# A change to a kernel

A Trainium2 kernel in Tile. Each change is traced through the code before it is run; then its result is given, and at the end why.

## The inputs

From the reference program:

~~~python
D_MODEL = 1024
BATCH = 1
SEQ = 256
DEPTH = 2
HEAD_DIM = 64
N_HEADS_SB = 8
N_HEADS_NSA = 8
NSA_KV_GROUPS = 2
NSA_HPG = N_HEADS_NSA // NSA_KV_GROUPS
W_SB = N_HEADS_SB * HEAD_DIM
W_NSA = N_HEADS_NSA * HEAD_DIM
CMP_BLOCK = 32
CMP_STRIDE = 16
CMP_HIDDEN = 256
SLC_BLOCK = 64
N_SELECT = 16
WINDOW = 512
Q_BLOCK = 128
REL_BUCKETS = 32
REL_MAX_DIST = 128
D_FF_DENSE = 2816
N_EXPERTS = 8
TOP_K = 2
D_FF_EXPERT = 3584
MOE_ROW_BLOCK = 256
NORM_EPS = 1e-6
FORCED_BLOCK_SCORE = 1e4
N_DENSE_LAYERS = (DEPTH + 1) // 2
N_MOE_LAYERS = DEPTH // 2
OFF_SB_Q = 0
OFF_SB_K = OFF_SB_Q + W_SB
OFF_SB_V = OFF_SB_K + W_SB
OFF_NSA_Q = OFF_SB_V + W_SB
OFF_NSA_KV = OFF_NSA_Q + W_NSA
OFF_NSA_GATE = OFF_NSA_KV + 3 * 2 * NSA_KV_GROUPS * HEAD_DIM
IN_COLS = OFF_NSA_GATE + 3 * N_HEADS_NSA
kernel_name = "hybrid_sb_nsa_moe_block"
_drawn_inputs = setup_inputs
def setup_inputs(seed: int = 0) -> dict:
    key = jax.random.key(seed)
    ks = iter(jax.random.split(key, 32))
    D, dh = D_MODEL, HEAD_DIM
    def nrm(shape, scale):
        return jax.random.normal(next(ks), shape, jnp.float32) * scale
    def gain(shape):
        return 1.0 + nrm(shape, 0.02)
    return {
        "x": nrm((BATCH, SEQ, D), 1.0),
        "c": nrm((BATCH, D), 1.0),
        "rel_table": nrm((REL_BUCKETS, N_HEADS_NSA), 0.2),
        "w_ada": nrm((DEPTH, D, 6 * D), 0.5 * D ** -0.5),
        "b_ada": nrm((DEPTH, 6 * D), 0.01),
        "g_pre_mix": gain((DEPTH, D)),
        "g_post_mix": gain((DEPTH, D)),
        "g_pre_ffn": gain((DEPTH, D)),
        "g_post_ffn": gain((DEPTH, D)),
        "w_in": nrm((DEPTH, D, IN_COLS), D ** -0.5),
        "w_out": nrm((DEPTH, W_SB + W_NSA, D), (W_SB + W_NSA) ** -0.5),
        "g_sb": gain((DEPTH, W_SB)),
        "g_nsa": gain((DEPTH, W_NSA)),
        "cmp_pos_k": nrm((DEPTH, CMP_BLOCK, dh), 0.5),
        "cmp_w1_k": nrm((DEPTH, CMP_BLOCK * dh, CMP_HIDDEN), (CMP_BLOCK * dh) ** -0.5),
        "cmp_w2_k": nrm((DEPTH, CMP_HIDDEN, dh), CMP_HIDDEN ** -0.5),
        "cmp_pos_v": nrm((DEPTH, CMP_BLOCK, dh), 0.5),
        "cmp_w1_v": nrm((DEPTH, CMP_BLOCK * dh, CMP_HIDDEN), (CMP_BLOCK * dh) ** -0.5),
        "cmp_w2_v": nrm((DEPTH, CMP_HIDDEN, dh), CMP_HIDDEN ** -0.5),
        "ffn_w_gate": nrm((N_DENSE_LAYERS, D, D_FF_DENSE), D ** -0.5),
        "ffn_w_up": nrm((N_DENSE_LAYERS, D, D_FF_DENSE), D ** -0.5),
        "ffn_w_down": nrm((N_DENSE_LAYERS, D_FF_DENSE, D), D_FF_DENSE ** -0.5),
        "moe_w_router": nrm((N_MOE_LAYERS, D, N_EXPERTS), D ** -0.5),
        "moe_b_router": nrm((N_MOE_LAYERS, N_EXPERTS), 0.01),
        "moe_w_gate": nrm((N_MOE_LAYERS, N_EXPERTS, D, D_FF_EXPERT), D ** -0.5),
        "moe_w_up": nrm((N_MOE_LAYERS, N_EXPERTS, D, D_FF_EXPERT), D ** -0.5),
        "moe_w_down": nrm((N_MOE_LAYERS, N_EXPERTS, D_FF_EXPERT, D), D_FF_EXPERT ** -0.5),
    }
def setup_inputs(seed=0):
    import zlib
    import numpy as np
    out = dict(_drawn_inputs(seed))
    spreads = {}
    factors = {'g_pre_mix': 3.091,
     'g_post_mix': 2.961,
     'g_post_ffn': 3.378,
     'g_sb': 5.659,
     'g_nsa': 3.492,
     'cmp_pos_k': 2.991}
    for name, (base, spread) in spreads.items():
        noise = np.random.default_rng([zlib.crc32(name.encode()), seed]).standard_normal(out[name].shape)
        drawn = base * np.exp(spread * noise) if base else spread * noise
        out[name] = jnp.asarray(drawn.astype(out[name].dtype))
    for name, factor in factors.items():
        out[name] = (out[name] * factor).astype(out[name].dtype)
    return out
~~~

## The kernel

This version passes the check below. Parts that the changes do not touch are left out, as marked.

~~~python
import math
from contextlib import ExitStack
import numpy as np
import concourse.bass as bass
import concourse.tile as tile
from concourse import mybir
F32 = mybir.dt.float32
F32R = mybir.dt.float32r
BF16 = mybir.dt.bfloat16
I32 = mybir.dt.int32
AF = mybir.ActivationFunctionType
OP = mybir.AluOpType
AX = mybir.AxisListType
PSUM = bass.MemoryType.PSUM
DRAM = bass.MemoryType.DRAM
P = 128
D = 1024
S = 256
L = 2
KT = D // P
FF = 2816
FE = 3584
E = 8
EPS = 1e-6
BIG = 1e30
U = 2048
NCMP = 15
W = 384
SM_C = 0
SM_BADA = 8
SM_G = SM_BADA + 96
SM_GO = SM_G + 64
SM_POS = SM_GO + 16
SM_W2 = SM_POS + 64
SM_WR = SM_W2 + 512
SM_N = SM_WR + 64
G_PRE_MIX, G_POST_MIX, G_PRE_FFN, G_POST_FFN = 0, 16, 32, 48
class Phase:
    def __init__(self, pool, **bufs):
        self.pool, self.bufs = pool, bufs
    def tile(self, shape, dtype, name, tag=None, bufs=1):
        return self.pool.tile(shape, dtype, name=name, tag=tag or name, bufs=self.bufs[tag] if tag else bufs)
class Kernel:
    def __init__(self, tc, ins, out, dbg=None, stop=None):
        self.tc, self.nc, self.ins, self.out = tc, tc.nc, ins, out
        self.dbg = dbg or {}
        self.stop = stop
    def dump(self, name, ap):
        if name in self.dbg:
            self.nc.sync.dma_start(self.dbg[name], ap)
    def run(self):
        tc, nc = self.tc, self.nc
        with ExitStack() as ctx:
            pool = lambda n, b, **k: ctx.enter_context(tc.tile_pool(name=n, bufs=b, **k))
# ... lines 55 to 74 stand in the diff
        tc, nc, const = self.tc, self.nc, self.const
        self.sm = const.tile([P, SM_N], F32, name="sm")
        nc.sync.dma_start(self.sm, self.ins["sm"])
        self.x = const.tile([P, 2, D], F32, name="x")
        nc.sync.dma_start(self.x, self.ins["x"].rearrange("(t p) d -> p t d", p=P))
        oh = st.tile([33, W], F32, name="oh")
        nc.sync.dma_start(oh, self.ins["onehot"])
        tab = st.tile([33, 8], F32, name="tab")
        nc.vector.memset(tab, BIG)
        rel = st.tile([32, 8], F32, name="rel")
        nc.sync.dma_start(rel, self.ins["rel_table"])
        nc.vector.tensor_scalar(tab[0:32], rel, -1.0, None, op0=OP.mult)
        nc.scalar.preload_act_table_set("natural_log_exp_and_others")
        jp = st.tile([P, P], F32, name="jp")
        nc.gpsimd.iota(jp, pattern=[[1, P]], base=0, channel_multiplier=-1, allow_small_or_imprecise_dtypes=True)
        self.ident = const.tile([P, P], F32, name="ident")
        nc.vector.tensor_scalar(self.ident, jp, 0.0, None, op0=OP.is_equal)
# ... lines 92 to 97 left out
        self.before = const.tile([P, P], F32, name="before")
        nc.vector.tensor_scalar(self.before, jp, 0.0, None, op0=OP.is_gt)
        self.one = const.tile([P, P], F32, name="one")
        nc.vector.memset(self.one, 1.0)
        self.slots = const.tile([P, P], F32, name="slots")
        nc.gpsimd.iota(self.slots, pattern=[[1, P]], base=0, channel_multiplier=0, allow_small_or_imprecise_dtypes=True)
        self.tie = const.tile([P, E, E], F32, name="tie")
        nc.gpsimd.iota(self.tie, pattern=[[-1, E], [1, E]], base=0, channel_multiplier=0, allow_small_or_imprecise_dtypes=True)
        nc.vector.tensor_scalar(self.tie, self.tie, 0.0, None, op0=OP.is_lt)
# ... lines 107 to 110 left out
        self.ones = const.tile([P, 1], F32, name="ones")
# ... lines 112 to 114 left out
        self.sel = const.tile([P, 32], F32, name="sel")
# ... lines 116 to 118 left out
        nc.scalar.activation(cc, cc, AF.Exp, scale=-1.0)
        nc.vector.tensor_scalar(cc, cc, 1.0, None, op0=OP.add)
        nc.vector.reciprocal(cc, cc)
        self.cpad = const.tile([P, 8, 32], F32, name="cpad")
        nc.vector.memset(self.cpad, 0.0)
        nc.vector.tensor_mul(self.cpad[:, :, 0], cc, self.sm[:, SM_C:SM_C + 8])
        self.modc = const.tile([P, L, 48], F32, name="modc")
# ... lines 126 to 129 left out
        scr = self.dr.tile([8, P, W], F32, name="scr")
# ... lines 131 to 134 left out
    def bank(self, tag, name):
        return self.psum.tile([P, 512], F32, name=name, tag=tag)
    def load(self, src):
        t = self.raw.tile([P, U], F32, name="raw")
        self.nc.sync.dma_start(t, src)
        return t
    def halves(self, src, k):
        nc = self.nc
        raw = self.load(src)
        for h in range(2):
            w = raw[:, h * (U // 2):(h + 1) * (U // 2)]
            hi = self.hl.tile([P, U // 2], F32R, name="whi")
            lo = self.hl.tile([P, U // 2], F32R, name="wlo")
            nc.scalar.activation(hi, w, AF.Copy)
            nc.vector.tensor_sub(lo, w, hi.bitcast(F32))
            yield h, hi.rearrange("p (k f) -> p k f", k=k), lo.rearrange("p (k f) -> p k f", k=k)
    def mm3(self, out, ahi, alo, bhi, blo, first, last):
        nc = self.nc
# ... lines 153 to 172 stand in the diff
        return self.sm[:, SM_G + which + 8 * l:SM_G + which + 8 * l + 8]
# ... lines 174 to 185 stand in the diff
            self.nc.scalar.preload_act_table_set("natural_log_exp_and_others")
    def norm(self, l, ph, gain, scale_i, shift_i):
        nc = self.nc
        ss = self.small.tile([P, 8], F32, name="ss")
        nc.vector.scalar_tensor_tensor(ss, self.mod(l, scale_i), 1.0, self.gcol(gain, l), op0=OP.add, op1=OP.mult)
        sh = self.mod(l, shift_i)
        xn = []
        for t in range(2):
            ssq = self.small.tile([P, 1], F32, name="ssq")
            scr = self.small.tile([P, D], BF16, name="scr", bufs=1)
            nc.scalar.activation(scr, self.x[:, t], AF.Square, accum_out=ssq)
            r = self.rstd(ssq, D, "rn")
            xt = ph.tile([P, D], F32, name="xn", tag="t4")
            nc.vector.tensor_scalar(xt, self.x[:, t], r, None, op0=OP.mult)
            xn.append(xt)
        def parts():
            for k2 in range(KT // 2):
# ... lines 203 to 207 left out
                hf = ph.tile([P, 2, S], F32, name="hf", tag="t2")
                for a in range(2):
                    k = 2 * k2 + a
                    if a:
                        nc.vector.tensor_scalar(hf[:, a], p[:, a], ss[:, k:k + 1], sh[:, k:k + 1], op0=OP.mult, op1=OP.add)
                    else:
                        nc.scalar.activation(hf[:, a], p[:, a], AF.Identity, scale=ss[:, k:k + 1], bias=sh[:, k:k + 1])
                yield k2, hf
        return xn, parts(), ss, sh
    def norm_parts(self, l, ph, gain, scale_i, shift_i):
        nc = self.nc
        hh = ph.tile([P, KT, S], F32R, name="hh", tag="h8")
        hl = ph.tile([P, KT, S], F32R, name="hlo", tag="h8")
        _, parts, _, _ = self.norm(l, ph, gain, scale_i, shift_i)
        for k2, hf in parts:
            sl = slice(2 * k2, 2 * k2 + 2)
            nc.scalar.activation(hh[:, sl], hf, AF.Copy)
            nc.vector.tensor_sub(hl[:, sl], hf, hh[:, sl].bitcast(F32))
        return hh, hl
    def gate_row(self, l, ph, gate_i, gain):
# ... lines 228 to 258 stand in the diff
        self.dump(f"h{l}", hh.bitcast(F32))
        win = self.ins["w_in"]
        def proj_t(u, name):
            p = self.bank("p", name).rearrange("p (m t) -> p m t", m=2)
            for h, hi, lo in self.halves(win[l * 11 + u], 4):
                for m in range(2):
                    for kk in range(4):
                        k, ms = 4 * h + kk, slice(P * m, P * m + P)
                        self.mm3(p[:, m], hi[:, kk, ms], lo[:, kk, ms], hh[:, k], hl[:, k], m == 0 and k == 0, k == KT - 1)
            return p
        def mm3t(out, k, t, hi, lo, first, last):
            ts = slice(P * t, P * t + P)
            nc.tensor.matmul(out, lhsT=hh[:, k, ts], rhs=hi, start=first, stop=False, skip_group_check=True)
            nc.tensor.matmul(out, lhsT=hh[:, k, ts], rhs=lo, start=False, stop=False, skip_group_check=True)
            nc.tensor.matmul(out, lhsT=hl[:, k, ts], rhs=hi, start=False, stop=last, skip_group_check=True)
        def proj(u, name):
            p = self.bank("p", name).rearrange("p (t f) -> p t f", t=2)
# ... lines 276 to 284 left out
        for kv in range(2):
            pos = self.sm[:, SM_POS + 32 * kv + 16 * l:SM_POS + 32 * kv + 16 * l + 16]
# ... lines 287 to 308 left out
        pg = self.bank("t", "pg")[:, 0:48].rearrange("p (t f) -> p t f", t=2)
        for t in range(2):
            for k in range(KT):
                mm3t(pg[:, t], k, t, grh[:, k], grl[:, k], k == 0, k == KT - 1)
        gt = ph.tile([P, 2, 8, 3], F32, name="gt")
        gf = gt.rearrange("p t h b -> p t (h b)")
        nc.vector.tensor_scalar(gf, pg, -80.0, None, op0=OP.max)
        nc.scalar.activation(gf, gf, AF.Exp, scale=-1.0)
        nc.vector.tensor_scalar(gf, gf, 1.0, None, op0=OP.add)
        nc.vector.reciprocal(gf, gf)
        kcT, vc = self.compress(l, ph, cb)
        on = ph.tile([P, 2, 4, S], F32R, name="on", tag="h8")
        ssn = self.sparse(l, ph, qn, ks, vs, kcT, vc, gt, on)
        self.dump(f"onsa{l}", on[:, 0].bitcast(F32))
        qT = ph.tile([P, 4, S], F32, name="qT", tag="qk")
        kT = ph.tile([P, 4, S], F32, name="kT", tag="qk")
# ... lines 325 to 337 stand in the diff
        gm = self.gate_row(l, ph, 2, G_POST_MIX)
        m = [ph.tile([P, D], F32, name="m", tag="t4") for t in range(2)]
# ... lines 340 to 363 stand in the diff
        kcT = ph.tile([P, NCMP], F32, name="kcT")
        vc = ph.tile([NCMP, 2, 64], F32, name="vc")
        for kv in range(2):
            p = self.bank("s", "cmp1")
            for h in range(2):
                w = self.load(self.ins["cmp_w1"][(2 * l + kv) * 2 + h]).rearrange("p (k f) -> p k f", k=8)
                for k in range(8):
                    g = k % 4
                    nc.tensor.matmul(p[32 * g:32 * g + 32, 0:256], lhsT=cb[:, kv, 8 * h + k, :], rhs=w[:, k],
                                     start=h == 0 and k < 4, stop=h == 1 and k >= 4, skip_group_check=True)
            s = ph.tile([P, 256], F32, name="cs")
            nc.scalar.activation(s, p[:, 0:256], AF.Copy)
            q = self.bank("t", "cmp2")
            for b in range(2):
                nc.tensor.matmul(q[:, 32 * b:32 * b + 32], lhsT=s[:, P * b:P * b + P], rhs=self.sel, start=True, stop=True)
            u = q[:, 0:64]
            a = ph.tile([P, 64], F32, name="ga", bufs=2)
# ... lines 381 to 391 left out
            for g in range(2):
                for b in range(2):
                    ns = slice(15 * g, 15 * g + 15)
# ... lines 395 to 403 left out
    def sparse(self, l, ph, qn, ks, vs, kcT, vc, gt, out):
        nc = self.nc
        ssn = ph.tile([P, 2], F32, name="ssn")
        for t in range(2):
            wd = P * (t + 1)
            ts = slice(P * t, P * t + P)
            po = self.bank("o", "po")
            first = [True, True]
            def pv(g, lhs, rhs, last):
                nc.tensor.matmul(po[64 * g:64 * g + 64, :], lhsT=lhs, rhs=rhs, start=first[g], stop=last,
                                 skip_group_check=True)
# ... lines 415 to 419 left out
            for b in range(2):
# ... lines 421 to 424 left out
                for z0 in range(0, 4, nz):
                    pl = [self.bank("s", "qk").rearrange("p (z s) -> p z s", s=wd) for g in range(2)]
                    for z in range(nz):
                        for g in range(2):
                            gs = slice(64 * g, 64 * g + 64)
                            nc.tensor.matmul(pl[g][:, z], lhsT=qn[gs, z0 + z, ts], rhs=ks[gs, b, 0:wd], start=z == 0, stop=True,
                                             skip_group_check=True)
# ... lines 432 to 459 left out
            pl = [self.bank("s", "qc") for g in range(2)]
# ... lines 461 to 496 left out
            pr = self.bank("t", "ssn")
# ... lines 498 to 501 left out
    def stick(self, l, ph, qT, kT, vv, out):
# ... lines 503 to 505 left out
        for pr in range(4):
            pz = [self.bank("s", "z") for r in range(2)]
            for r in range(2):
                nc.tensor.matmul(pz[r][:, 0:S], lhsT=kT[rs[r], pr, 0:P], rhs=qT[rs[r], pr, :], start=True, stop=False,
                                 skip_group_check=True)
            for r in range(2):
                nc.tensor.matmul(pz[r][:, S:S + P], lhsT=kT[rs[r], pr, P:S], rhs=qT[rs[r], pr, P:S], start=False, stop=False,
                                 skip_group_check=True)
            for r in range(2):
                for o in (0, S):
                    nc.tensor.matmul(pz[r][:, o:o + P], lhsT=self.identb, rhs=self.maskb, start=False, stop=True,
                                     skip_group_check=True)
            po = self.bank("t", "sbo")
            ws = []
            for r in range(2):
# ... lines 521 to 528 left out
                nc.tensor.matmul(pz[r][:, S:S + P], lhsT=self.negtri, rhs=e[:, S:S + P], start=False, stop=True,
                                 skip_group_check=True)
# ... lines 531 to 536 left out
            for r in range(2):
                hs = slice(64 * (2 * pr + r), 64 * (2 * pr + r) + 64)
                nc.tensor.matmul(po[rs[r], P:S], lhsT=vv[:, 1, hs], rhs=ws[r][:, S:S + P], start=False, stop=True,
                                 skip_group_check=True)
            sq = ph.tile([P, S], F32, name="sqs", tag="t2")
            nc.scalar.activation(sq, po[:, 0:S], AF.Square)
            g1 = self.sm[:, SM_GO + 8 * l + pr:SM_GO + 8 * l + pr + 1]
            nc.scalar.activation(out[:, 0, pr], po[:, 0:S], AF.Copy, scale=g1)
            nc.vector.scalar_tensor_tensor(out[:, 1, pr], po[:, 0:S], g1, out[:, 0, pr].bitcast(F32), op0=OP.mult, op1=OP.subtract)
            for t in range(2):
                nc.tensor.matmul(prs[:, 4 * t + pr:4 * t + pr + 1], lhsT=sq[:, P * t:P * t + P], rhs=self.ones, start=True, stop=True)
        sss = ph.tile([P, 2], F32, name="sss")
        nc.vector.tensor_reduce(sss, prs[:, 0:8].rearrange("p (t k) -> p t k", k=4), axis=AX.X, op=OP.add)
        return sss
    def ffn(self, l, ph):
        nc = self.nc
        hh, hl = self.norm_parts(l, ph, G_PRE_FFN, 4, 3)
        self.dump(f"hf{l}", hh.bitcast(F32))
# ... lines 555 to 567 stand in the diff
            for tag, name in (("p", "ffn_gate"), ("s", "ffn_up")):
                p = self.bank(tag, name).rearrange("p (m t) -> p m t", m=2)
                for h, hi, lo in self.halves(self.ins[name][u], 4):
                    for m in range(2):
                        for kk in range(4):
                            k, ms = 4 * h + kk, slice(P * m, P * m + P)
                            self.mm3(p[:, m], hi[:, kk, ms], lo[:, kk, ms], hh[:, k], hl[:, k], m == 0 and k == 0, k == KT - 1)
                pp.append(p)
            if pend:
                down(*pend)
            sg = ph.tile([P, 2, S], F32, name="sg", bufs=2)
            self.last_silu = nc.scalar.activation(sg, pp[0], AF.Silu)
            nc.vector.tensor_mul(sg, sg, pp[1])
            gh = ph.tile([P, 2, S], F32R, name="gh", bufs=2)
            gl = ph.tile([P, 2, S], F32R, name="gl", bufs=2)
# ... lines 583 to 598 stand in the diff
        wr = self.sm[:, SM_WR:SM_WR + 64].rearrange("p (k e) -> p k e", k=8)
        pl = self.bank("o", "logits")
# ... lines 601 to 653 stand in the diff
            nc.scalar.activation(xh[:, t], xn[t], AF.Copy)
            nc.vector.tensor_sub(xl[:, t], xn[t], xh[:, t].bitcast(F32))
        f = ph.tile([P, 2, D], F32, name="f")
        def down(e, c, acc, gh, gl):
            for u in range(2):
                for h, hi, lo in self.halves(self.ins["moe_down"][e, 2 * c + u], 1):
                    k = 2 * u + h
                    for n in range(2):
                        ns = slice(512 * n, 512 * n + 512)
                        self.mm3(acc[n], gh[:, k], gl[:, k], hi[:, 0, ns], lo[:, 0, ns],
                                 c == 0 and k == 0, c == nch - 1 and k == 3)
        def gather(e2):
            pm = ph.tile([P, 2, 2, P], F32R, name="pm", tag="t2")
# ... lines 667 to 673 stand in the diff
                p = self.bank("t", "gather").rearrange("p (a s) -> p a s", a=2)
                xg = ph.tile([P, 2, 2 * P], F32, name="xg", tag="t2")
                for a in range(2):
                    k = 2 * k2 + a
                    for t in range(2):
                        for x in (xh, xl):
                            nc.tensor.matmul(p[:, a], lhsT=x[:, t, P * k:P * k + P], rhs=pm[:, t], start=t == 0 and x is xh,
                                             stop=t == 1 and x is xl, skip_group_check=True)
                    nc.vector.tensor_scalar(xg[:, a], p[:, a], ss[:, k:k + 1], sh[:, k:k + 1], op0=OP.mult, op1=OP.add)
                sl = slice(2 * k2, 2 * k2 + 2)
                nc.scalar.activation(xgh[:, sl], xg, AF.Copy)
                nc.vector.tensor_sub(xgl[:, sl], xg, xgh[:, sl].bitcast(F32))
            p = self.bank("t", "pmT").rearrange("p (a t s) -> p a t s", a=2, t=2)
            for a in range(2):
                for t in range(2):
                    nc.tensor.transpose(p[:, a, t], pm[:, t, a].bitcast(F32), self.ident)
            pmT = ph.tile([P, 2, 2, P], F32R, name="pmTs", bufs=2)
# ... lines 691 to 696 stand in the diff
            if a == 0:
                xgh, xgl, pmT = nxt
            acc = [self.bank("o", "yacc") for n in range(2)]
            pend = None
            for c in range(nch):
                pp = []
                for tag, name in (("p", "moe_gate"), ("s", "moe_up")):
                    p = self.bank(tag, name)
                    for u in range(2):
                        for h, hi, lo in self.halves(self.ins[name][e, 2 * c + u], 2):
                            for kk in range(2):
                                k = 4 * u + 2 * h + kk
                                self.mm3(p, xgh[:, k, es], xgl[:, k, es], hi[:, kk], lo[:, kk], k == 0, k == KT - 1)
                    pp.append(p)
                if pend:
                    down(e, *pend)
                sg = ph.tile([P, 512], F32, name="sg", tag="t2")
                self.last_silu = nc.scalar.activation(sg, pp[0], AF.Silu)
                nc.vector.tensor_mul(sg, sg, pp[1])
                tr = self.bank("t", "gT")
                for j in range(4):
                    nc.tensor.transpose(tr[:, P * j:P * j + P], sg[:, P * j:P * j + P], self.ident)
                gh = ph.tile([P, 4, P], F32R, name="gh", bufs=2)
                gl = ph.tile([P, 4, P], F32R, name="gl", bufs=2)
                trv = tr.rearrange("p (k s) -> p k s", k=4)
                nc.scalar.activation(gh, trv, AF.Copy)
                nc.vector.tensor_sub(gl, trv, gh.bitcast(F32))
                pend = (c, acc, gh, gl)
# ... lines 725 to 731 stand in the diff
            yl = ph.tile([P, D], F32R, name="yl")
            for n in range(2):
                ns = slice(512 * n, 512 * n + 512)
                nc.scalar.activation(yh[:, ns], acc[n], AF.Copy)
                nc.vector.tensor_sub(yl[:, ns], acc[n], yh[:, ns].bitcast(F32))
            for t in range(2):
                for n in range(2):
                    ns = slice(512 * n, 512 * n + 512)
                    p = self.bank("t", "scatter")
                    nc.tensor.matmul(p, lhsT=pmT[:, a, t], rhs=yh[:, ns], start=True, stop=False)
                    nc.tensor.matmul(p, lhsT=pmT[:, a, t], rhs=yl[:, ns], start=False, stop=True)
                    if e == 0:
# ... lines 744 to 756 stand in the diff
            with tc.For_i(0, E, 1) as e:
# ... lines 758 to 764 stand in the diff
                nc.vector.tensor_copy(pmT, pt[:, 0:2 * P].rearrange("p (t s) -> p t s", t=2))
                xg = ov.tile([P, KT, P], F32, name="oxg", tag="t4")
                for h in range(2):
                    p = self.bank("p", "over").rearrange("p (a s) -> p a s", a=4)
                    for a in range(4):
                        k = 4 * h + a
                        for t in range(2):
                            for x in (xh, xl):
                                nc.tensor.matmul(p[:, a], lhsT=x[:, t, P * k:P * k + P].bitcast(F32), rhs=pm[:, t],
                                                 start=t == 0 and x is xh, stop=t == 1 and x is xl)
                        nc.vector.tensor_scalar(xg[:, k], p[:, a], ss[:, k:k + 1], sh[:, k:k + 1], op0=OP.mult, op1=OP.add)
                acc = [self.bank("o", "over") for n in range(2)]
                for c in range(FE // 512):
                    pp = []
                    for name in ("moe_gate", "moe_up"):
                        p = self.bank("p", "over")
# ... lines 781 to 791 left out
                    for j in range(4):
                        nc.tensor.transpose(tr[:, P * j:P * j + P], sg[:, P * j:P * j + P], self.ident)
                    g = ov.tile([P, 4, P], F32, name="og", tag="t2")
                    nc.vector.tensor_copy(g, tr.rearrange("p (k s) -> p k s", k=4))
                    for u in range(2):
                        w = self.load(self.ins["moe_down"][bass.ds(e, 1), 2 * c + u].rearrange("o p f -> (o p) f"))
                        w = w.rearrange("p (k f) -> p k f", k=2)
                        for kk in range(2):
                            for n in range(2):
                                nc.tensor.matmul(acc[n], lhsT=g[:, 2 * u + kk], rhs=w[:, kk, 512 * n:512 * n + 512],
                                                 start=c == 0 and u == 0 and kk == 0,
                                                 stop=c == FE // 512 - 1 and u == 1 and kk == 1)
                y = ov.tile([P, D], F32, name="oy", tag="t4")
                for n in range(2):
                    ns = slice(512 * n, 512 * n + 512)
                    nc.vector.tensor_copy(y[:, ns], acc[n])
                    for t in range(2):
# ... lines 809 to 815 stand in the diff
def t5_bucket(n):
    n = np.maximum(n, 0)
    large = 16 + (np.log(np.maximum(n, 1).astype(np.float32) / 16) / math.log(128 / 16) * 16).astype(np.int32)
    return np.where(n < 16, n, np.minimum(large, 31))
def onehot():
    dist = 255 - np.arange(W)
    oh = np.zeros((33, W), np.float32)
    oh[np.where(dist < 0, 32, t5_bucket(dist)), np.arange(W)] = 1.0
    return oh
def lay_out(inputs):
    a = {k: np.asarray(v) for k, v in inputs.items()}
    o = {"x": a["x"].reshape(S, D), "rel_table": a["rel_table"], "onehot": onehot()}
    def cols(v):
# ... lines 829 to 831 left out
    pos = [a[f"cmp_pos_{n}"].reshape(L, 16, P).transpose(2, 0, 1).reshape(P, -1) for n in "kv"]
# ... lines 833 to 861 left out
def kernel(**inputs):
# ... lines 863 to 865 left out
    arrays, ins = {}, {}
    for name, a in lay_out(inputs).items():
        arrays[f"in_{name}_dram"] = a
        ins[name] = nc.dram_tensor(f"in_{name}_dram", a.shape, mybir.dt.from_np(a.dtype), kind="ExternalInput").ap()
# ... lines 870 to 874 left out
~~~

## The check

Each version is built for the chip and then run in the instruction-level simulator with its race detector on. The run must end, and the outputs must be finite and agree with the reference within bounds. A version can fail by a data race, a semaphore race, a deadlock, NaN or inf, wrong values, a read of memory that it has not written, or a refusal by the build. The simulator fills memory that was never written with NaN and refuses most reads of bytes that still belong to an earlier tile. Tile gives a tile its slot at its first write; tiles of one tag take their slots in the order in which the code first writes them, while other ready work may be reordered; a deadlock over slots is found when the kernel is built.

## Change 1, to the kernel above

~~~diff
--- before.py
+++ after.py
@@ -55,20 +55,19 @@
             self.const = pool("const", 1)
             self.small = pool("small", 2)
             self.raw = pool("raw", 6)
-            self.hl = pool("hl", 3)
+            self.hl = pool("hl", 4)
             self.psum = pool("psum", 2, space=PSUM)
             self.dr = pool("dr", 1, space=DRAM)
             with tc.tile_pool(name="set", bufs=1, reuse_waits="tile") as st:
                 self.setup(st)
-            for c in range(4):
-                self.ada(0, c)
+            self.ada(0, 0, 1, 2, 3)
             for l in range(L):
                 with tc.tile_pool(name=f"mix{l}", bufs=1, reuse_waits="tile") as ph:
                     self.mixer(l, Phase(ph, t4=5, t2=6, qk=4, h8=3))
                 if self.stop == f"mix{l}":
                     return
                 with tc.tile_pool(name=f"ffn{l}", bufs=1, reuse_waits="tile") as ph:
-                    self.moe(l, Phase(ph, t4=2, t2=3)) if l else self.ffn(l, Phase(ph, t4=2, t2=3, h8=2))
+                    self.moe(l, Phase(ph, t4=3, t2=3)) if l else self.ffn(l, Phase(ph, t4=3, t2=3, h8=2))
                 if self.stop == f"ffn{l}":
                     return
     def setup(self, st):
@@ -153,20 +152,27 @@
         nc.tensor.matmul(out, lhsT=ahi, rhs=bhi, start=first, stop=False, skip_group_check=True)
         nc.tensor.matmul(out, lhsT=ahi, rhs=blo, start=False, stop=False, skip_group_check=True)
         nc.tensor.matmul(out, lhsT=alo, rhs=bhi, start=False, stop=last, skip_group_check=True)
-    def ada(self, l, chunk):
-        nc = self.nc
-        p = self.bank("p", "ada")
-        for h in range(2):
-            w = self.load(self.ins["w_ada"][(l * 12 + chunk) * 2 + h]).rearrange("p (k f) -> p k f", k=4)
-            for g in range(4):
-                nc.tensor.matmul(p[32 * g:32 * g + 32, :], lhsT=self.cpad[:, 4 * h + g, :], rhs=w[:, g, :],
-                                 start=h == 0, stop=h == 1, skip_group_check=True)
-        s = self.small.tile([P, 512], F32, name="adas", bufs=1)
-        nc.scalar.activation(s, p, AF.Copy)
-        for j in range(4):
-            nc.tensor.matmul(p[:, j:j + 1], lhsT=s[:, 128 * j:128 * j + 128], rhs=self.ones, start=True, stop=True)
-        o = 4 * chunk
-        nc.vector.tensor_add(self.modc[:, l, o:o + 4], p[:, 0:4], self.sm[:, SM_BADA + 48 * l + o:SM_BADA + 48 * l + o + 4])
+    def ada(self, l, *chunks, pe=True):
+        nc = self.nc
+        for chunk in chunks:
+            p = self.bank("p", "ada")
+            s = self.small.tile([P, 512], F32, name="adas", bufs=1)
+            for h in range(2):
+                w = self.load(self.ins["w_ada"][(l * 12 + chunk) * 2 + h]).rearrange("p (k f) -> p k f", k=4)
+                for g in range(4):
+                    if pe:
+                        nc.tensor.matmul(p[32 * g:32 * g + 32, :], lhsT=self.cpad[:, 4 * h + g, :], rhs=w[:, g, :],
+                                         start=h == 0, stop=h == 1, skip_group_check=True)
+                    elif h == 0 and g == 0:
+                        nc.vector.tensor_scalar(s, w[:, g], self.cpad[:, 0, 0:1], None, op0=OP.mult)
+                    else:
+                        nc.vector.scalar_tensor_tensor(s, w[:, g], self.cpad[:, 4 * h + g, 0:1], s, op0=OP.mult, op1=OP.add)
+            if pe:
+                nc.scalar.activation(s, p, AF.Copy)
+            for j in range(4):
+                nc.tensor.matmul(p[:, j:j + 1], lhsT=s[:, 128 * j:128 * j + 128], rhs=self.ones, start=True, stop=True)
+            o = 4 * chunk
+            nc.vector.tensor_add(self.modc[:, l, o:o + 4], p[:, 0:4], self.sm[:, SM_BADA + 48 * l + o:SM_BADA + 48 * l + o + 4])
     def mod(self, l, i):
         return self.modc[:, l, 8 * i:8 * i + 8]
     def gcol(self, which, l):
@@ -174,12 +180,13 @@
     def rstd(self, ssq, n, name):
         nc = self.nc
         v, r, a = (self.small.tile(list(ssq.shape), F32, name=name + c) for c in "vra")
-        nc.vector.tensor_scalar(v, ssq, 1.0 / n, EPS, op0=OP.mult, op1=OP.add)
         nc.scalar.activation(r, ssq, AF.Ln, scale=1.0 / n, bias=self.epst)
         nc.scalar.activation(r, r, AF.Exp, scale=-0.5)
-        nc.vector.tensor_mul(a, r, r)
-        nc.vector.scalar_tensor_tensor(a, a, -0.5, v, op0=OP.mult, op1=OP.mult)
-        nc.vector.scalar_tensor_tensor(r, a, 1.5, r, op0=OP.add, op1=OP.mult)
+        nc.gpsimd.tensor_scalar(v, ssq, -0.5 / n, -0.5 * EPS, op0=OP.mult, op1=OP.add)
+        nc.gpsimd.tensor_mul(a, r, r)
+        nc.gpsimd.tensor_mul(a, a, v)
+        nc.gpsimd.tensor_scalar(a, a, 1.5, None, op0=OP.add)
+        nc.gpsimd.tensor_mul(r, r, a)
         return r
     def exp_tables(self):
         with self.tc.issue_after(self.last_silu.ins):
@@ -228,31 +235,26 @@
         nc = self.nc
         gc = self.small.tile([P, 8], F32, name="gc")
         nc.vector.tensor_mul(gc, self.mod(l, gate_i), self.gcol(gain, l))
-        gm = ph.tile([P, D], F32, name="gm")
+        gm = ph.tile([P, D], F32, name="gm", tag="t4")
         for h in range(2):
             p = self.bank("p", "gmT")
             for k in range(4):
                 nc.tensor.transpose(p[:, P * k:P * k + P], gc[:, 4 * h + k:4 * h + k + 1].to_broadcast([P, P]), self.ident)
             nc.scalar.activation(gm[:, 512 * h:512 * h + 512], p, AF.Copy)
         return gm
-    def update(self, ph, t, src, gm):
-        nc = self.nc
-        n = len(src)
-        w = D // n
-        ssq = self.small.tile([P, n], F32, name="ssu")
+    def update(self, ph, t, src, gm, eng):
+        nc = self.nc
+        ssq = self.small.tile([P, 2], F32, name="ssu")
         scr = self.small.tile([P, D], BF16, name="scr", bufs=1)
-        for i in range(n):
-            nc.scalar.activation(scr[:, w * i:w * i + w], src[i], AF.Square, accum_out=ssq[:, i:i + 1])
-        s1 = ssq
-        if n > 1:
-            s1 = self.small.tile([P, 1], F32, name="ssv")
-            nc.vector.tensor_reduce(s1, ssq, axis=AX.X, op=OP.add)
+        mg = ph.tile([P, D], F32, name="mg", tag="t4")
+        for i in range(2):
+            cs = slice(512 * i, 512 * i + 512)
+            nc.scalar.activation(scr[:, cs], src[i], AF.Square, accum_out=ssq[:, i:i + 1])
+            eng.tensor_mul(mg[:, cs], src[i], gm[:, cs])
+        s1 = self.small.tile([P, 1], F32, name="ssv")
+        nc.gpsimd.tensor_add(s1, ssq[:, 0:1], ssq[:, 1:2])
         r = self.rstd(s1, D, "ru")
-        tmp = ph.tile([P, D], F32, name="tmp", tag="t4")
-        for i in range(n):
-            cs = slice(w * i, w * i + w)
-            nc.vector.scalar_tensor_tensor(tmp[:, cs], src[i], r, gm[:, cs], op0=OP.mult, op1=OP.mult)
-            nc.vector.tensor_add(self.x[:, t, cs], self.x[:, t, cs], tmp[:, cs])
+        nc.vector.scalar_tensor_tensor(self.x[:, t], mg, r, self.x[:, t], op0=OP.mult, op1=OP.add)
     def mixer(self, l, ph):
         nc = self.nc
         hh, hl = self.norm_parts(l, ph, G_PRE_MIX, 1, 0)
@@ -325,13 +327,15 @@
         vv = ph.tile([P, 2, 512], F32, name="vv", tag="qk")
         for u in range(2):
             nc.scalar.activation(qT[:, 2 * u:2 * u + 2], proj_t(5 + u, "pq"), AF.Copy, scale=0.125)
-        self.ada(l, 4)
+        if l == 0:
+            self.ada(l, 4, 5)
         for u in range(2):
             nc.scalar.activation(kT[:, 2 * u:2 * u + 2], proj_t(7 + u, "pk"), AF.Copy)
-        self.ada(l, 5)
+        if l == 0:
+            self.ada(l, 6, 7)
         for u in range(2):
             nc.scalar.activation(vv[:, :, 256 * u:256 * u + 256], proj(9 + u, "pv"), AF.Copy)
-        self.ada(l, 6)
+        self.ada(l, *((8, 9) if l == 0 else (9, 10, 11)))
         os_ = ph.tile([P, 2, 4, S], F32R, name="os", tag="h8")
         sss = self.stick(l, ph, qT, kT, vv, os_)
         self.dump(f"osb{l}", os_[:, 0].bitcast(F32))
@@ -340,24 +344,30 @@
         for half, o, sq in ((1, on, ssn), (0, os_, sss)):
             r = self.rstd(sq, 512, "ro")
             acc = [[self.bank("po"[t], "wo") for n in range(2)] for t in range(2)]
+            parts = []
+            def products(t, k, hi, lo):
+                ts = slice(P * t, P * t + P)
+                for n in range(2):
+                    ns = slice(512 * n, 512 * n + 512)
+                    self.mm3(acc[t][n], o[:, 0, k, ts], o[:, 1, k, ts], hi[:, 0, ns], lo[:, 0, ns], k == 0, k == 3)
             for u in range(2):
                 for kk, hi, lo in self.halves(self.ins["w_out"][(l * 2 + half) * 2 + u], 1):
-                    k = 2 * u + kk
-                    for t in range(2):
-                        ts = slice(P * t, P * t + P)
-                        for n in range(2):
-                            ns = slice(512 * n, 512 * n + 512)
-                            self.mm3(acc[t][n], o[:, 0, k, ts], o[:, 1, k, ts], hi[:, 0, ns], lo[:, 0, ns], k == 0, k == 3)
-                self.ada(l, 7 + 2 * (1 - half) + u)
+                    parts.append((2 * u + kk, hi, lo))
+                    products(0, *parts[-1])
+                    if half:
+                        products(1, *parts[-1])
             for t in range(2):
+                if t and not half:
+                    for w in parts:
+                        products(1, *w)
                 for n in range(2):
                     ns = slice(512 * n, 512 * n + 512)
                     if half:
                         nc.scalar.activation(m[t][:, ns], acc[t][n], AF.Copy, scale=r[:, t:t + 1])
                     else:
                         nc.vector.scalar_tensor_tensor(m[t][:, ns], acc[t][n], r[:, t:t + 1], m[t][:, ns], op0=OP.mult, op1=OP.add)
-        for t in range(2):
-            self.update(ph, t, [m[t]], gm)
+                if not half:
+                    self.update(ph, t, [m[t][:, 0:512], m[t][:, 512:1024]], gm, nc.gpsimd)
         self.dump(f"xm{l}", self.x)
     def compress(self, l, ph, cb):
         nc = self.nc
@@ -555,13 +565,21 @@
         acc = [[self.bank("to"[t], "acc") for n in range(2)] for t in range(2)]
         nu = FF // 256
         def down(u, gh, gl):
-            for kk, hi, lo in self.halves(self.ins["ffn_down"][u], 1):
-                for t in range(2):
-                    ts = slice(P * t, P * t + P)
-                    for n in range(2):
-                        ns = slice(512 * n, 512 * n + 512)
-                        self.mm3(acc[t][n], gh[:, kk, ts], gl[:, kk, ts], hi[:, 0, ns], lo[:, 0, ns],
-                                 u == 0 and kk == 0, u == nu - 1 and kk == 1)
+            def products(t, kk, hi, lo):
+                ts = slice(P * t, P * t + P)
+                for n in range(2):
+                    ns = slice(512 * n, 512 * n + 512)
+                    self.mm3(acc[t][n], gh[:, kk, ts], gl[:, kk, ts], hi[:, 0, ns], lo[:, 0, ns],
+                             u == 0 and kk == 0, u == nu - 1 and kk == 1)
+            parts = []
+            for part in self.halves(self.ins["ffn_down"][u], 1):
+                parts.append(part)
+                products(0, *part)
+                if u < nu - 1:
+                    products(1, *part)
+            if u == nu - 1:
+                for part in parts:
+                    products(1, *part)
         pend = None
         for u in range(nu):
             pp = []
@@ -583,16 +601,16 @@
             nc.scalar.activation(gh, sg, AF.Copy)
             nc.vector.tensor_sub(gl, sg, gh.bitcast(F32))
             pend = (u, gh, gl)
-            if u == 3:
-                self.ada(l, 11)
+            if u == 4:
                 gm = self.gate_row(l, ph, 5, G_POST_FFN)
-            if u >= 5 and u % 2:
-                self.ada(1, (u - 5) // 2)
+            if u < 2:
+                self.ada(0, 10 + u, pe=False)
+            else:
+                self.ada(1, u - 2, pe=False)
         down(*pend)
-        self.ada(1, 3)
         self.exp_tables()
         for t in range(2):
-            self.update(ph, t, acc[t], gm)
+            self.update(ph, t, acc[t], gm, nc.vector)
         self.dump(f"xf{l}", self.x)
     def route(self, ph, parts):
         nc = self.nc
@@ -601,53 +619,52 @@
         for k2, hf in parts:
             for a in range(2):
                 k = 2 * k2 + a
-                for t in range(2):
-                    nc.tensor.matmul(pl[:, E * t:E * t + E], lhsT=hf[:, a, P * t:P * t + P], rhs=wr[:, k],
-                                     start=k == 0 and t == 0, stop=k == KT - 1, skip_group_check=True)
+                nc.tensor.matmul(pl[0:E, 0:S], lhsT=wr[:, k], rhs=hf[:, a], start=k == 0, stop=k == KT - 1)
+        lT = ph.tile([E, S], F32, name="lT", tag="t2")
+        nc.vector.tensor_copy(lT, pl[0:E, 0:S])
+        for t in range(2):
+            nc.tensor.transpose(pl[:, E * t:E * t + E], lT[:, P * t:P * t + P], self.ident[0:E, 0:E])
         new = lambda n, *s: ph.tile([P, 2, *s], F32, name=n)
-        pr, wt, posm, sel = new("pr", E), new("wt", E), new("posm", E), new("sel", E)
-        v = new("v")
-        bc = lambda a: a[:, :, None].to_broadcast([P, 2, E])
+        pr, wt, pos, sel = new("pr", E), new("wt", E), new("pos", E), new("sel", E)
+        gt, eq = new("cgt", E, E), new("ceq", E, E)
         nc.vector.tensor_tensor(pr, pl[:, 0:2 * E].rearrange("p (t e) -> p t e", t=2),
                                 self.brow[:, None, :].to_broadcast([P, 2, E]), op=OP.add)
-        nc.vector.tensor_reduce(v, pr, axis=AX.X, op=OP.max)
-        nc.vector.tensor_tensor(pr, pr, bc(v), op=OP.subtract)
-        nc.scalar.activation(pr, pr, AF.Exp)
-        nc.vector.tensor_reduce(v, pr, axis=AX.X, op=OP.add)
-        nc.vector.reciprocal(v, v)
-        nc.vector.tensor_tensor(pr, pr, bc(v), op=OP.mult)
-        gt, eq = (ph.tile([P, E, E], F32, name=n, bufs=2) for n in ("cgt", "ceq"))
         for t in range(2):
             mine = pr[:, t, :, None].to_broadcast([P, E, E])
             other = pr[:, t, None, :].to_broadcast([P, E, E])
-            nc.vector.tensor_tensor(gt, other, mine, op=OP.is_gt)
-            nc.vector.tensor_tensor(eq, other, mine, op=OP.is_equal)
-            nc.vector.tensor_mul(eq, eq, self.tie)
-            nc.vector.tensor_add(gt, gt, eq)
-            nc.vector.tensor_reduce(sel[:, t], gt, axis=AX.X, op=OP.add)
+            nc.vector.tensor_tensor(gt[:, t], other, mine, op=OP.is_gt)
+            nc.vector.tensor_tensor(eq[:, t], other, mine, op=OP.is_equal)
+        nc.vector.tensor_mul(eq, eq, self.tie[:, None].to_broadcast([P, 2, E, E]))
+        nc.vector.tensor_add(gt, gt, eq)
+        nc.vector.tensor_reduce(sel, gt, axis=AX.X, op=OP.add)
         nc.vector.tensor_scalar(sel, sel, 2.0, None, op0=OP.is_lt)
-        nc.vector.tensor_mul(wt, pr, sel)
-        nc.vector.tensor_reduce(v, wt, axis=AX.X, op=OP.add)
-        nc.vector.reciprocal(v, v)
-        nc.vector.tensor_tensor(wt, wt, bc(v), op=OP.mult)
         pp = self.bank("o", "places")
         nc.tensor.matmul(pp[:, 0:E], lhsT=self.before, rhs=sel[:, 0], start=True, stop=True)
         nc.tensor.matmul(pp[:, E:2 * E], lhsT=self.before, rhs=sel[:, 1], start=True, stop=False)
         nc.tensor.matmul(pp[:, E:2 * E], lhsT=self.one, rhs=sel[:, 0], start=False, stop=True)
         nc.tensor.matmul(pp[:, 2 * E:3 * E], lhsT=self.one, rhs=sel[:, 0], start=True, stop=False)
         nc.tensor.matmul(pp[:, 2 * E:3 * E], lhsT=self.one, rhs=sel[:, 1], start=False, stop=True)
-        nc.vector.scalar_tensor_tensor(posm, pp[:, 0:2 * E].rearrange("p (t e) -> p t e", t=2), 1.0, sel, op0=OP.add, op1=OP.mult)
-        nc.vector.tensor_scalar(posm, posm, -1.0, None, op0=OP.add)
+        nc.vector.tensor_copy(pos, pp[:, 0:2 * E].rearrange("p (t e) -> p t e", t=2))
         most = ph.tile([P, 1], F32, name="most")
         nc.vector.tensor_reduce(most, pp[:, 2 * E:3 * E], axis=AX.X, op=OP.max)
         mosti = ph.tile([P, 1], I32, name="mosti")
         nc.vector.tensor_copy(mosti, most)
-        return wt, posm, mosti
+        def weights():
+            v = new("v")
+            bc = v[:, :, None].to_broadcast([P, 2, E])
+            nc.vector.tensor_reduce(v, pr, axis=AX.X, op=OP.max)
+            nc.vector.tensor_tensor(wt, pr, bc, op=OP.subtract)
+            nc.scalar.activation(wt, wt, AF.Exp)
+            nc.vector.tensor_mul(wt, wt, sel)
+            nc.vector.tensor_reduce(v, wt, axis=AX.X, op=OP.add)
+            nc.vector.reciprocal(v, v)
+            nc.vector.tensor_tensor(wt, wt, bc, op=OP.mult)
+        return wt, pos, sel, mosti, weights
     def moe(self, l, ph):
         tc, nc = self.tc, self.nc
         nch = FE // 512
         xn, parts, ss, sh = self.norm(l, ph, G_PRE_FFN, 4, 3)
-        wt, posm, mosti = self.route(ph, parts)
+        wt, pos, sel, mosti, weights = self.route(ph, parts)
         xh = ph.tile([P, 2, D], F32R, name="xh")
         xl = ph.tile([P, 2, D], F32R, name="xl")
         for t in range(2):
@@ -667,7 +684,8 @@
             for t in range(2):
                 for a in range(2):
                     e = 2 * e2 + a
-                    nc.vector.tensor_scalar(pm[:, t, a], self.slots, posm[:, t, e:e + 1], None, op0=OP.is_equal)
+                    nc.vector.tensor_scalar(pm[:, t, a], self.slots, pos[:, t, e:e + 1], sel[:, t, e:e + 1],
+                                            op0=OP.is_equal, op1=OP.mult)
             xgh = ph.tile([P, KT, 2 * P], F32R, name="xgh", bufs=2)
             xgl = ph.tile([P, KT, 2 * P], F32R, name="xgl", bufs=2)
             for k2 in range(KT // 2):
@@ -691,6 +709,7 @@
             nc.scalar.activation(pmT, p, AF.Copy)
             return xgh, xgl, pmT
         nxt = gather(0)
+        weights()
         for e in range(E):
             e2, a = divmod(e, 2)
             es = slice(P * a, P * a + P)
@@ -725,7 +744,6 @@
                 if c == 3 and a == 1 and e < E - 1:
                     nxt = gather(e2 + 1)
                 if c == 3 and e == 4:
-                    self.ada(l, 11)
                     gm = self.gate_row(l, ph, 5, G_POST_FFN)
             down(e, *pend)
             yh = ph.tile([P, D], F32R, name="yh")
@@ -744,13 +762,13 @@
                         nc.vector.tensor_scalar(f[:, t, ns], p, wt[:, t, e:e + 1], None, op0=OP.mult)
                     else:
                         nc.vector.scalar_tensor_tensor(f[:, t, ns], p, wt[:, t, e:e + 1], f[:, t, ns], op0=OP.mult, op1=OP.add)
-        self.overflow(ph, f, xh, xl, ss, sh, wt, posm, mosti)
+        self.overflow(ph, f, xh, xl, ss, sh, wt, pos, sel, mosti)
         self.dump(f"f{l}", f)
         nc.scalar.preload_act_table_set("natural_log_exp_and_others")
         for t in range(2):
-            self.update(ph, t, [f[:, t]], gm)
+            self.update(ph, t, [f[:, t, 0:512], f[:, t, 512:1024]], gm, nc.vector)
             nc.sync.dma_start(self.out.rearrange("o (t p) d -> p (o t) d", p=P)[:, t], self.x[:, t])
-    def overflow(self, ov, f, xh, xl, ss, sh, wt, posm, mosti):
+    def overflow(self, ov, f, xh, xl, ss, sh, wt, pos, sel, mosti):
         tc, nc = self.tc, self.nc
         most = nc.values_load(mosti[0:1, 0:1], min_val=0, max_val=S)
         with tc.If(most > P):
@@ -758,7 +776,8 @@
                 pm = ov.tile([P, 2, P], F32, name="opm", tag="t2")
                 pmT = ov.tile([P, 2, P], F32, name="opmT", tag="t2")
                 for t in range(2):
-                    nc.vector.tensor_scalar(pm[:, t], self.slots, float(P), posm[:, t, 0:1], op0=OP.add, op1=OP.is_equal)
+                    nc.vector.tensor_scalar(pm[:, t], self.slots, float(P), pos[:, t, 0:1], op0=OP.add, op1=OP.is_equal)
+                    nc.vector.tensor_scalar(pm[:, t], pm[:, t], sel[:, t, 0:1], None, op0=OP.mult)
                 pt = self.bank("p", "over")
                 for t in range(2):
                     nc.tensor.transpose(pt[:, P * t:P * t + P], pm[:, t], self.ident)
@@ -809,7 +828,7 @@
                         p = self.bank("t", "over")
                         nc.tensor.matmul(p, lhsT=pmT[:, t], rhs=y[:, ns], start=True, stop=True)
                         nc.vector.scalar_tensor_tensor(f[:, t, ns], p, wt[:, t, 0:1], f[:, t, ns], op0=OP.mult, op1=OP.add)
-                for a in (posm, wt):
+                for a in (pos, sel, wt):
                     rot = ov.tile([P, 2, E - 1], F32, name="rot")
                     nc.vector.tensor_copy(rot, a[:, :, 1:E])
                     nc.vector.tensor_copy(a[:, :, 0:E - 1], rot)
~~~

### Trace

**Step 1. Hunks in order.**
- Pools: `hl` goes from 3 to 4 slots (tags `whi`, `wlo`, 4096 B each). `t4` goes from 2 to 3 in both ffn phases.
- `ada`: takes several chunks, and `pe=False` builds `s` on VectorE. It touches `adas`, `raw` and bank `p`.
- `rstd`: the Newton step moves to GpSimd and `v` is rescaled.
- `gate_row`/`update`: `gm` moves to `t4`. A new `mg` (`t4`) holds `src*gm`, then one fused update of `self.x`.
- `mixer`: the ada schedule changes. The w_out products for t=1 are deferred when `half == 0`, and `update` is called inside the loop.
- `ffn`: the last `down` is split by t, and ada calls run at every u.
- `route`: transposed logits, `lT`, comparison of logits, `pos` and `sel` instead of `posm`, late `weights()`.
- `gather`/`overflow`: a mask by `sel`, and a rotation of three tiles.

**Step 2. Are all modc columns written before their reads?** `mod(l, i)` reads chunks 2i and 2i+1.
- Layer 0: the start gives 0-3, and `norm_parts(..., 1, 0)` reads 0-3. The mixer gives 4,5, then 6,7, then 8,9. Its `gate_row(…, 2, …)` reads 4,5, and the ffn norm (4, 3) reads 6-9.
- In ffn, u=0 gives chunk 10 and u=1 gives 11. `gate_row` 5 at u=4 reads 10,11.
- Layer 1: u=2 gives chunk 0, u=6 gives 4, u=10 gives 8 (nu = 2816/256 = 11). Mixer 1 adds 9,10,11 before the moe norm reads 6-9 and before the moe `gate_row` reads 10,11.

All 24 chunks appear once, each ahead of its reader.

**Step 3. Does the VectorE form compute the same sum?** The PE form puts `sum_h c_k·w_k` in row 32g, zeros elsewhere, then sums partitions with `self.ones`. With `pe=False`, h=0, g=0 writes `s = w[:,0]*cpad[:,0,0:1]`. The other seven trips add `w[:,g]*cpad[:,4h+g,0:1]`; the last is k=7. Column 0 of `cpad` is the gated c, by `tensor_mul(self.cpad[:, :, 0], …)`. `lhsT=s[:,128j:…]` with `ones` then sums over partitions, so the total is equal. `p` is first written by those four matmuls. Each `start=True` clears bits, not data, by the Trainium skill's PSUM page, so columns 0-3 survive and only 0:4 is read.

**Step 4. Can the slots deadlock there?** `adas` has one slot, freed once its four matmuls have read it. They need a `p` bank, and only earlier `p` tiles (such as this u's `ffn_gate`, `gmT`, and the previous `ada`'s) precede it. Those named are freed by Silu, by the copy to `gm` and by the previous `ada`'s `tensor_add`, which need no later ada. `acc` occupies both `t` and both `o` banks, and ada uses neither. No cycle forms.

**Step 5. `rstd` algebra.** v = -0.5·(ssq/n + EPS), a = r²·v + 1.5, r = r·a. The old form had a = -0.5·r²·v + 1.5, so these are equal. Every `ssq` is an SBUF tile (`ssq`, `ssn`, `sss`, `ssv`), so GpSimd meets no PSUM.

**Step 6. `update` operands.** The mixer passes `nc.gpsimd` with `m[t]` and `gm`, both SBUF. The ffn passes PSUM `acc[t]` with `nc.vector`, one PSUM input. The moe passes `f`, SBUF. Result: `x = mg*r + x`, as before. In ffn, ScalarE's Square and VectorE's multiply both read `acc[t][i]` with no data link between them. Two engines reading one bank at once is a collision. Does anything order them? Both accesses go to one tile, and Tile serializes any same-bank pair of two engines within a tensor, reads included. That ordering comes from the tracker rather than from the data.

**Step 7. `t4` life.** Mixer tail: `gm`, m0, m1, mg0, mg1 are 5 tiles for 5 slots. In ffn and moe, the `xn` pair is spent before `gm`; `gm` plus two `mg`, or `gm` plus `oxg` and `oy`, makes 3. Uses of `t4` in the omitted mixer lines are not visible.

**Step 8. Deferred w_out products.** For half=0, `parts` gathers k=0,1,2,3, so four `whi` and four `wlo` stay live until `products(1, …)`. `hl` has exactly 4 of each, and no `halves` call comes between. With 4 slots it does not lock. `acc[1]` starts at k=0 (`k == 0`) and stops at k=3. `products` reads the current iteration's `acc` and `o`. `acc[0]` is read before `products(1)` runs, in separate banks (`p` against `o`). For half=1 both are issued at once.

**Step 9. Last `down`.** At u=10, t=0 takes kk=0,1, then t=1 takes kk=0,1. Two pairs are held of 4. `start` is false there, since `acc[1]` was started at u=0. `stop` falls at kk=1.

**Step 10. `route` logits.** `lhsT=wr[:,k]` is [128,8] and `rhs=hf[:,a]` is [128,256], giving [8,256], 1 KiB in one bank. Eight accumulations run with start at k=0. The copy to `lT` is [8,256]. The transpose of [8,128] with `ident[0:8,0:8]` gives [128,8] at columns 0:8 and 8:16. It overwrites columns that the copy has read, in the same tile, so the dependency is tracked. Both transposes finish before `pr` reads 0:16, and all 128 partitions are written.

**Step 11. Selection.** Comparing logits gives the probabilities' order. `gt`, `eq` are [P,2,8,8], `tie` is broadcast over t, and the reduction gives [P,2,8]. Every `gt[:,t]` and `eq[:,t]` is written before the joint multiply. `weights()` computes exp(l-max)·sel over its sum, where the softmax denominator cancels. `bc` is taken before `v` is written, but it is only an address; the reduction writes `v` before use. `wt` is written there, before e=0 reads it.

**Step 12. Masks.** An unselected token now has a pos that may equal a slot, but `op1=OP.mult` by `sel` zeroes it. Both pointer scalars are fp32. Overflow multiplies by `sel[:,t,0:1]`, and the rotation includes `sel`, so trip e sees expert e for all three tiles.

**Step 13. Space.** `hl` adds 8192 B. The ffn phases trade `gm` for one `t4` slot at no net cost. In moe the visible part is raw 49152, hl 32768, phase tiles about 96 KB, and const plus small about 21 KB, near 201 KB of about 213 KB. The omitted setup lines may hold a bias table, so the total cannot be formed; this stays a residual risk.

**Step 14. Weighing.** No printed line gives a wrong value, an unwritten read or a slot cycle. The riskiest new access is the ScalarE and VectorE pair on `acc[t][i]`, closed by same-bank serialization on `eng.tensor_mul(mg[:, cs], src[i], …)`. Next come the exactly full `hl` slots, closed by `pool("hl", 4)`. A refusal for space is the main remaining possibility. The forecast is a pass.

Verdict before the run: it passes the check (chance of passing: 84 in 100).

### Result

The version passed the check.

## Why change 1 passed

A near version deadlocked:

~~~text
DeadlockException: Deadlock detected!
Tile oxg_14680 (needed by I-14657, BassTileConditionalBlock from kernel.py::773) is waiting for a slot of tag 't4' of pool 'ffn1' (bufs=2); only 1 of that tag's slots is held (by gm_10918), but this control-flow block can't start until as many are free as its body uses.
If the tiles on a line above must be live at the same time, raise bufs= for their tag or give some of them another tag.
  line 889, in kernel: with tile.TileContext(nc) as tc:
~~~

From that version to this one:

~~~diff
--- before.py
+++ after.py
@@ -68,5 +68,5 @@
                     return
                 with tc.tile_pool(name=f"ffn{l}", bufs=1, reuse_waits="tile") as ph:
-                    self.moe(l, Phase(ph, t4=2, t2=3)) if l else self.ffn(l, Phase(ph, t4=2, t2=3, h8=2))
+                    self.moe(l, Phase(ph, t4=3, t2=3)) if l else self.ffn(l, Phase(ph, t4=3, t2=3, h8=2))
                 if self.stop == f"ffn{l}":
                     return
@@ -336,6 +336,5 @@
         for u in range(2):
             nc.scalar.activation(vv[:, :, 256 * u:256 * u + 256], proj(9 + u, "pv"), AF.Copy)
-        if l == 0:
-            self.ada(l, 8, 9)
+        self.ada(l, *((8, 9) if l == 0 else (9, 10, 11)))
         os_ = ph.tile([P, 2, 4, S], F32R, name="os", tag="h8")
         sss = self.stick(l, ph, qT, kT, vv, os_)
@@ -603,8 +602,10 @@
             nc.vector.tensor_sub(gl, sg, gh.bitcast(F32))
             pend = (u, gh, gl)
-            if u == 3:
+            if u == 4:
                 gm = self.gate_row(l, ph, 5, G_POST_FFN)
-            if u < 7:
-                self.ada(*(((0, 10, 11), (1, 0, 1), (1, 2, 3), (1, 4, 5), (1, 6, 7), (1, 8, 9), (1, 10, 11))[u]), pe=False)
+            if u < 2:
+                self.ada(0, 10 + u, pe=False)
+            else:
+                self.ada(1, u - 2, pe=False)
         down(*pend)
         self.exp_tables()
~~~

The tight place is tag `t4` of pool `ffn1`. `gate_row` now writes `gm` there (`name="gm", tag="t4"`) at `e == 4`, and the final `update` calls read it, so `gm` holds a slot across `overflow`. The body of `tc.If(most > P)` writes `oxg` and `oy`, both `t4`, so it uses two slots. With `gm` held, three are needed, and `self.moe(l, Phase(ph, t4=3, t2=3))` gives three.

The near version had `t4=2`. Its message names exactly this: `oxg_14680` waits in a `BassTileConditionalBlock`, `gm_10918` holds one slot, and the block "can't start until as many are free as its body uses". One was free, two were used. The rule comes from the message: where a tag's tiles are first written in its body, a control-flow block must have as many of that tag's slots free as its body uses before it starts. No run separates the first hunk from the other two, but they move `ada` and `gate_row` calls in the mixer and the dense ffn, and neither changes pool `ffn1`. Before change 1, `gm` had a tag of its own, so two `t4` slots sufficed.

In the written order the deferred `w_out` products keep four `whi` and four `wlo` live at once; `pool("hl", 4)` provides them. A smaller pool there was not run.

On a chip. No chip run of this version is shown, and a pass in the simulator leaves that open.

The trace in hindsight. The forecast was right. Step 7 decided it: `gm` plus `oxg` and `oy` makes 3 against `t4=3`. It did not state the block's entry rule, and step 14 left this place out of its ranking. Step 8 is false in "`acc[0]` is read before `products(1, …)` runs": the code gives only written order and nothing printed makes TensorE wait; the separate banks, tags `p` and `o`, are the protection. Step 13's "phase tiles about 96 KB" holds on a recount: the large visible tiles sum to 96256 B, with `yh` as large as `yl`. The build settles the doubt over space. Step 6 rests on Tile's same-bank serialization, and the simulator run found no race there. Steps 7 and 13 leave omitted lines open.

To carry over. When a tile that lives across a `tc.If`, and that its body does not use, moves into a tag that the block's body also uses, count the held tile plus every tile of that tag in the body against `bufs`, even if the body's tiles could take turns.
